# A change to a kernel

A Trainium2 kernel in Tile. Each change is traced through the code before it is run; then its result is given, and at the end why.

## The inputs

From the reference program:

~~~python
D_MODEL = 1024
BATCH = 1
SEQ = 512
DEPTH = 2
HEAD_DIM = 64
MIX_WIDTH = D_MODEL
ATT_Q_HEADS = (MIX_WIDTH // 2) // HEAD_DIM
ATT_KV_HEADS = 2
ATT_GROUP = ATT_Q_HEADS // ATT_KV_HEADS
ATT_WIDTH = ATT_Q_HEADS * HEAD_DIM
ATT_KV_WIDTH = ATT_KV_HEADS * HEAD_DIM
WINDOW = 128
BLOCK = 128
RWKV_HEADS = (MIX_WIDTH // 4) // HEAD_DIM
RWKV_WIDTH = RWKV_HEADS * HEAD_DIM
DECAY_LORA = 64
ICLR_LORA = 64
GATE_LORA = 128
RWKV_GN_EPS = 64e-5
CONV_WIDTH = MIX_WIDTH - ATT_WIDTH - RWKV_WIDTH
CONV_K = 3
ATT_PROJ_WIDTH = ATT_WIDTH + 2 * ATT_KV_WIDTH
RWKV_SIZES = (RWKV_WIDTH, RWKV_WIDTH, RWKV_WIDTH, DECAY_LORA, ICLR_LORA, GATE_LORA)
RWKV_PROJ_WIDTH = 3 * RWKV_WIDTH + DECAY_LORA + ICLR_LORA + GATE_LORA
CONV_PROJ_WIDTH = 3 * CONV_WIDTH
PROJ_WIDTH = ATT_PROJ_WIDTH + RWKV_PROJ_WIDTH + CONV_PROJ_WIDTH
D_FF = 2816
N_MOD = 9
EPS = 1e-6
GRID_W = 64
CTX_LEN = 256
D_MIX = D_MODEL
MLSTM_HEADS = 4
MLSTM_WIDTH = D_MIX // 2
MLSTM_HD = MLSTM_WIDTH // MLSTM_HEADS
def setup_inputs(seed=0):
    out = dict(first_inputs(seed))
    for name, value in second_inputs(seed + 1).items():
        if name != "x":
            out[name + "_2"] = value
    return out
def setup_inputs(seed=0):
    import zlib
    import numpy as np
    out = dict(_drawn_inputs(seed))
    spreads = {}
    factors = {'att_q_gain': 5.88,
     'att_k_gain': 6.168,
     'att_sinks': 10.823,
     'rwkv_w_w2': 8.0,
     'rwkv_a0': 2.925,
     'rwkv_a_w2': 3.176,
     'rwkv_gn_w': 2.806,
     'rwkv_gn_b': 8.0,
     'g_mlstm_norm_2': 12.375,
     'b_dw_2': 8.0,
     'g_conv_ln_2': 12.567,
     'b_conv_ln_2': 33.431,
     'g_post_mix_2': 2.802,
     'g_pre_mlp_2': 2.76,
     'g_post_mlp_2': 2.88}
    for name, (base, spread) in spreads.items():
        noise = np.random.default_rng([zlib.crc32(name.encode()), seed]).standard_normal(out[name].shape)
        drawn = base * np.exp(spread * noise) if base else spread * noise
        out[name] = __import__('jax').numpy.asarray(drawn.astype(out[name].dtype))
    for name, factor in factors.items():
        out[name] = (out[name] * factor).astype(out[name].dtype)
    return out
~~~

## The kernel

This version passes the check below. Parts that the changes do not touch are left out, as marked.

~~~python
import math
from contextlib import ExitStack
import numpy as np
import concourse.bass as bass
import concourse.tile as tile
from concourse import mybir
F32 = mybir.dt.float32
F32R = mybir.dt.float32r
BF16 = mybir.dt.bfloat16
I32 = mybir.dt.int32
AF = mybir.ActivationFunctionType
ALU = mybir.AluOpType
# ... lines 13 to 15 left out
T = 512
# ... lines 17 to 22 left out
GN_EPS = 64e-5
# ... lines 24 to 26 left out
for _l in range(DEPTH):
    _COLW += [(f"g_ffn1{_l}", 8), (f"g_mix{_l}", 8), (f"g_ffn2{_l}", 8), (f"b_ada{_l}", 72),
              (f"qg{_l}", 1), (f"kg{_l}", 1), (f"sink{_l}", 8), (f"mu{_l}", 8), (f"w0{_l}", 2),
              (f"a0{_l}", 2), (f"kk{_l}", 2), (f"ka{_l}", 2), (f"rk{_l}", 2), (f"gnw{_l}", 2),
# ... lines 31 to 52 left out
def _pack(i):
# ... lines 54 to 60 left out
    for l in range(DEPTH):
# ... lines 62 to 69 left out
        for key, name in (("w0", "rwkv_w0"), ("a0", "rwkv_a0"), ("kk", "rwkv_k_k"), ("ka", "rwkv_k_a"),
# ... lines 71 to 140 left out
    same = p[:, None] // 64 == p[None] // 64
# ... lines 142 to 158 left out
class Norm:
    def __init__(self, k, pool, tag, hs, n, gkey, sh, sc):
        self.k, self.pool, self.tag, self.hs, self.n, self.sh = k, pool, tag, hs, n, sh
        self.gs = k.small.tile([128, 8], F32, name="gs", tag="gs")
        k.nc.vector.scalar_tensor_tensor(self.gs, sc, 1.0, k.col(gkey, 0, 8), ALU.add, ALU.mult)
        self.X = None
    def __call__(self, acc, sl):
# ... lines 166 to 171 left out
        for j in range(8):
# ... lines 173 to 175 left out
            if j % 2:
                nc.scalar.activation(t, t, AF.Identity, bias=b, scale=g)
            else:
                nc.vector.tensor_scalar(t, t, g, b, ALU.mult, ALU.add)
            hi, lo = self.X[j]
            nc.scalar.copy(hi[:, sl], t)
            nc.vector.tensor_sub(lo[:, sl], t, hi[:, sl].bitcast(F32))
class Kernel:
# ... lines 184 to 190 left out
        self.wraw = pool("wraw", 2)
        self.whp = pool("whp", 4)
# ... lines 193 to 206 left out
    def col(self, key, j=0, n=1):
        o, w = _OFF[key]
        return self.cols[:, o + j:o + j + n]
# ... lines 210 to 225 left out
    def ada_piece(self, pool, src, b0, key, j0, cbs, names):
        nc = self.nc
        outs = [self.modp.tile([128, 8], F32, name=n, tag=n) for n in names]
        def step(j):
# ... lines 230 to 234 left out
            if j == 7:
                for ot in outs:
                    nc.vector.tensor_add(ot, ot, self.col(key, j0, 8))
# ... lines 238 to 255 left out
        raw = self.wraw.tile([128, 1024], F32, name="raw", tag="raw")
        nc.sync.dma_start(raw[:, :n], src)
        wh = self.whp.tile([128, 1024], F32R, name="wh", tag="wh")
# ... lines 259 to 264 left out
        wh, wl = W
# ... lines 266 to 271 left out
    def sweep(self, panels, segs, consume, head=0, tail=0, done=None):
# ... lines 273 to 280 left out
        groups = [(list(range(head)), segs)] if head else []
        groups += [([p], parts) for p in range(head, np_ - tail)]
        if tail:
            groups.append((list(range(np_ - tail, np_)), segs))
# ... lines 285 to 297 left out
    def split(self, hi, lo, src):
        self.nc.scalar.copy(hi, src)
        self.nc.vector.tensor_sub(lo, src, hi.bitcast(F32))
    def split_new(self, pool, src, tag, n=T, **k):
        hi = pool.tile([128, n], F32R, name=tag + "h", tag=tag, **k)
        lo = pool.tile([128, n], F32R, name=tag + "l", tag=tag, **k)
        self.split(hi, lo, src)
        return hi, lo
# ... lines 306 to 320 left out
    def stat(self, srcs, sel, n, pp):
# ... lines 322 to 324 left out
        pool, tag = pp
# ... lines 326 to 330 left out
    def spread(self, rs, n, w, pp, wp=None):
        nc = self.nc
        pool, tag = pp
        ps = pool.tile([128, 512], F32, name="spr", tag=tag)[:, :n]
        for j in range(n // 128):
            if w == 1:
                lhs = rs[:, j:j + 1].to_broadcast([128, 128])
            else:
                lhs = wp.tile([128, 128], F32, name="wide", tag="wide", bufs=1 if self.own else 2)
                nc.vector.tensor_copy(lhs.rearrange("p (w e) -> p w e", w=w),
                                      rs[:, j * w:(j + 1) * w].unsqueeze(2).to_broadcast([128, w, 128 // w]))
            nc.tensor.matmul(ps[:, j * 128:(j + 1) * 128], lhs, self.ident, start=True, stop=True)
        return ps
    def sq_add(self, acc, src, first):
        nc = self.nc
        if first:
            nc.scalar.activation(acc, src, AF.Square)
        else:
            t = self.tmp.tile([128, T], F32, name="sqt", tag="nt")[:, :src.shape[-1]]
            nc.scalar.activation(t, src, AF.Square)
            nc.vector.tensor_add(acc, acc, t)
    def rms_scale(self, acc, n):
        nc = self.nc
        pp = (self.pmx, "mx")
        st = self.stat([acc], self.meanc, n, pp)
        v = self.scratch("rsv")[:, :n // 128]
        nc.vector.tensor_scalar(v, st[:, :, 0], EPS, None, ALU.add)
        return self.spread(self.rsqrt(v), n, 1, pp)
    def group_rsqrt(self, sq, n, pp, mul, eps):
        st = self.stat([sq], self.c1[:, CI_HS:CI_HS + 2], n, pp)
        v = self.scratch("rsv")[:, :n // 64]
        st = st.rearrange("p j w -> p (j w)")
        if eps is None:
            self.nc.vector.tensor_scalar(v, st, mul, None, ALU.max)
        else:
            self.nc.vector.tensor_scalar(v, st, mul, eps, ALU.mult, ALU.add)
        return self.rsqrt(v)
    def sigmoid(self, dst, src, bias=0.0, scale=-1.0):
        nc = self.nc
        nc.scalar.activation(dst, src, AF.Exp, bias=bias, scale=scale)
        nc.vector.tensor_scalar(dst, dst, 1.0, None, ALU.add)
        nc.vector.reciprocal(dst, dst)
    def ffn(self, l, which, norm, gt, nxt, before=(), ada=()):
# ... lines 374 to 419 left out
    def attention(self, l, ap, Q, kn, v):
        nc = self.nc
        pp = (self.pmy, "my")
        def scales(z):
            sq = self.tmp.tile([128, T], F32, name="asq", tag="nt")
            nc.scalar.activation(sq, z, AF.Square)
            return self.group_rsqrt(sq, T, pp, 1.0 / 64, EPS)
        kg = self.small.tile([128, 1], F32, name="kg", tag="kg")
        nc.vector.tensor_mul(kg, self.col(f"kg{l}"), self.col(f"qg{l}"))
        sp = self.spread(scales(kn), T, 2, pp, ap)
        nc.vector.scalar_tensor_tensor(kn, kn, kg, sp, ALU.mult, ALU.mult)
# ... lines 431 to 437 left out
        for j in range(4):
# ... lines 439 to 443 left out
            for g in range(2):
                rows = slice(64 * g, 64 * g + 64)
                sink = self.col(f"sink{l}", j + 4 * g)
                for tp in range(2):
# ... lines 448 to 453 left out
                        nc.tensor.matmul(ps[:, i, (0 if qt else 128):], q[rows, qt * 128:(qt + 1) * 128],
                                         kn[rows, k0:(qt + 1) * 128], start=True, stop=True)
                    if tp == 0:
                        nc.vector.memset(s[:, 0, 0:128], -BIG)
                        nc.vector.tensor_add(s[:, 0, 128:], ps[:, 0, 128:], mask[:, 128:])
                        nc.vector.tensor_add(s[:, 1], ps[:, 1], mask)
                    else:
                        nc.vector.tensor_add(s, ps, mask.unsqueeze(1).to_broadcast([128, 2, 256]))
                    nc.vector.tensor_reduce(mx, s, AX.X, ALU.max)
                    sc = qs[:, 2 * tp:2 * tp + 2, g]
                    nm = ap.tile([128, 2], F32, name="anm", tag="anm", bufs=3)
                    nc.vector.tensor_mul(nm, mx, sc)
                    nc.vector.tensor_scalar(nm, nm, sink, -1.0, ALU.max, ALU.mult)
                    sm = ap.tile([128, 2, 2], F32, name="asm", tag="asm", bufs=3)
                    for i in range(2):
                        nc.scalar.activation(s[:, i], s[:, i], AF.Exp, bias=nm[:, i:i + 1],
                                             scale=sc[:, i:i + 1], accum_out=sm[:, 0, i:i + 1])
                    nc.scalar.activation(sm[:, 1], nm, AF.Exp, bias=sink)
                    nc.vector.tensor_add(sm[:, 0], sm[:, 0], sm[:, 1])
                    nc.vector.reciprocal(sm[:, 0], sm[:, 0])
                    for i in range(2):
                        nc.vector.tensor_scalar(s[:, i], s[:, i], sm[:, 0, i:i + 1], None, ALU.mult)
                    pt = self.pmy.tile([128, 2, 2, 128], F32, name="pt", tag="my")
                    for i in range(2):
                        for b in range(2):
                            if 2 * tp + i or b:
                                nc.tensor.transpose(pt[:, i, b, :], s[:, i, b * 128:(b + 1) * 128], self.ident)
                    ptt = ap.tile([128, 2, 2, 128], F32, name="ptt", tag="ptt", bufs=2)
                    lo = 0 if tp else 128
                    nc.scalar.copy(flat(ptt)[:, lo:], flat(pt)[:, lo:])
                    for i in range(2):
                        qt = 2 * tp + i
                        bs = [1] if qt == 0 else [0, 1]
                        for n_, b in enumerate(bs):
                            nc.tensor.matmul(po[rows, qt * 128:(qt + 1) * 128], vt[:, qt - 1 + b, rows],
                                             ptt[:, i, b, :], start=n_ == 0, stop=n_ == len(bs) - 1)
            nc.scalar.copy(q, po)
    def rwkv_lora(self, l, rp):
        nc = self.nc
        self.lora = rp.tile([128, 512], F32, name="lora", tag="lora")
        nc.sync.dma_start(self.lora, self.a["lora"][l])
        self.neg = rp.tile([128, 4], F32, name="neg", tag="neg")
        nc.vector.tensor_scalar(self.neg[:, 0:2], self.col(f"w0{l}", 0, 2), -1.0, None, ALU.mult)
        nc.vector.tensor_scalar(self.neg[:, 2:4], self.col(f"a0{l}", 0, 2), -1.0, None, ALU.mult)
        self.chm = rp.tile([128, 256], BF16, name="chm", tag="chm")
        nc.gpsimd.memset(self.chm, 1.0)
        nc.gpsimd.memset(self.chm.rearrange("p (c t) -> p c t", t=64)[:, :, 0:1], 0.0)
        self.idb = rp.tile([128, 64], F32, name="idb", tag="idb")
        for hd in range(2):
            hr = slice(64 * hd, 64 * hd + 64)
            nc.vector.tensor_copy(self.idb[hr], self.ident[hr, hr])
        self.SS = [None, None]
        self.mu1 = rp.tile([128, 8], F32, name="mu1", tag="mu1")
        nc.vector.tensor_scalar(self.mu1, self.col(f"mu{l}", 0, 8), -1.0, 1.0, ALU.mult, ALU.add)
    def shift(self, l, dst, ps, j, sl, last):
        nc = self.nc
        n = sl.stop - sl.start
        mu = self.col(f"mu{l}", j)
        nc.scalar.activation(dst[:, sl], ps, AF.Copy, scale=self.mu1[:, j:j + 1])
        c = sl.start
        nc.vector.scalar_tensor_tensor(dst[:, c + 1:sl.stop], ps[:, 0:n - 1], mu, dst[:, c + 1:sl.stop], ALU.mult, ALU.add)
        if c:
            nc.vector.scalar_tensor_tensor(dst[:, c:c + 1], last, mu, dst[:, c:c + 1], ALU.mult, ALU.add)
        if sl.stop < T:
            nc.scalar.copy(last, ps[:, n - 1:n])
    def rwkv_group(self, l, rp, P, p, hf):
        nc = self.nc
        N = 256
        lora, neg = self.lora, self.neg
        pp = (self.pmx, "mx")
        bd = self.c1[:, CI_BD:CI_BD + 128]
        C4 = lambda z: z.rearrange("p (c t) -> p c t", t=64)
        tl = lambda nm, bufs=2: rp.tile([128, N], F32, name=nm, tag=nm, bufs=bufs)
        ps = lambda nm: self.pmx.tile([128, 512], F32, name=nm, tag="mx")[:, :N]
        pc = slice(p * 128, (p + 1) * 128)
        r, k, v, wa, gd = (P[j][:, N * hf:N * hf + N] for j in (p, 2 + p, 4 + p, 6, 7))
        if p == 0:
            nc.scalar.activation(wa[0:64], wa[0:64], AF.Tanh)
            self.sigmoid(gd, gd)
        RAV = rp.tile([128, 4, 3, 64], F32, name="RAV", tag="RAV", bufs=2)
        BKB = rp.tile([128, 4, 2, 64], F32, name="BKB", tag="BKB", bufs=2)
        pz = ps("pz")
        nc.tensor.matmul(pz, lora[0:64, pc], wa[0:64, :], start=True, stop=True)
        dec = tl("dec")
        self.sigmoid(dec, pz, bias=neg[:, p:p + 1])
        cum = tl("cum")
        nc.vector.tensor_tensor_scan(cum, self.chm, dec, 0.0, ALU.mult, ALU.add)
# ... lines 541 to 556 stand in the diff
        nc.vector.tensor_mul(BKB[:, :, 0, :], C4(kk), C4(ip))
        nc.vector.tensor_scalar(al, al, 1.0, self.col(f"ka{l}", p), ALU.subtract, ALU.mult)
        nc.vector.scalar_tensor_tensor(k, al, 1.0, k, ALU.add, ALU.mult)
# ... lines 560 to 580 stand in the diff
        nc.vector.tensor_mul(yp, yp, r)
        return yp
    def rwkv_chunks(self, rp, p, RAV, BKB, ep, yp):
        nc = self.nc
        cs = range(4)
        idb = self.idb
        hr = [slice(0, 64), slice(64, 128)]
        ot = [slice(64, 128), slice(0, 64)]
        I64 = [self.ident[0:64, 0:64], self.ident[64:128, 64:128]]
        g1m = self.c1[:, CI_G1:CI_G1 + 128].unsqueeze(1).to_broadcast([128, 4, 128])
        G1, BKt, UV = [], [], []
        for hd in range(2):
            pg = self.pmx.tile([128, 4, 128], F32, name="pG1", tag="mx")
            for i, c in enumerate(cs):
                if hd == 0:
                    nc.tensor.matmul(pg[:, i, :], BKB[hr[0], c, :, :], RAV[hr[0], c, 0:2, :], start=True, stop=True)
                else:
                    for z in range(2):
                        nc.tensor.matmul(pg[hr[z], i, :], BKB[hr[1], c, 1 - z, :], RAV[hr[1], c, 0:2, :], start=True, stop=True)
            G = rp.tile([128, 4, 128], F32, name="G1", tag=f"G1{hd}", bufs=2)
            nc.vector.tensor_mul(G, pg, g1m)
            G1.append(G)
            pb = self.pmx.tile([128, 2, 4, 64], F32, name="pbk", tag="mx")
            for i, c in enumerate(cs):
                if hd == 0:
                    nc.tensor.transpose(pb[:, 0, i, :], BKB[hr[0], c, :, :], I64[0])
                    nc.tensor.transpose(pb[:, 1, i, :], RAV[hr[0], c, 1:3, :], I64[0])
                else:
                    for z in range(2):
                        nc.tensor.matmul(pb[hr[z], 0, i, :], BKB[hr[1], c, 1 - z, :], I64[1], start=True, stop=True)
                        nc.tensor.matmul(pb[hr[z], 1, i, :], RAV[hr[1], c, 2 - z, :], I64[1], start=True, stop=True)
            tk = rp.tile([128, 2, 4, 64], F32, name="tk", tag=f"tk{hd}", bufs=2)
# ... lines 613 to 618 stand in the diff
        lvm = lambda n: self.c1[:, CI_LV + 64 * n:CI_LV + 64 * n + 64].unsqueeze(1).to_broadcast([128, 4, 64])
        idb4 = idb.unsqueeze(1).to_broadcast([128, 4, 64])
        TT = rp.tile([128, 4, 64], F32, name="TT", tag="cT", bufs=2)
        Tm = rp.tile([128, 4, 64], F32, name="Tm", tag="cB", bufs=2)
        for n in range(6):
            Lm = rp.tile([128, 4, 64], F32, name="Lm", tag="cC", bufs=2)
            nc.vector.tensor_mul(Lm, LT, lvm(n))
            px = self.pmx.tile([128, 4, 64], F32, name="px", tag="mx")
            for i in range(4):
                for hd in range(2):
                    nc.tensor.matmul(px[hr[hd], i, :], Lm[hr[hd], i, :],
                                     idb[hr[hd], :] if n == 0 else Tm[hr[hd], i, :], start=True, stop=True)
            if n == 0:
# ... lines 632 to 637 stand in the diff
            for i in range(4):
                for hd in range(2):
                    nc.tensor.matmul(pt[hr[hd], 0, i, :], X1[hr[hd], i, :], TT[hr[hd], i, :], start=True, stop=True)
            if n < 5:
                for i in range(4):
                    for hd in range(2):
# ... lines 644 to 655 stand in the diff
                nc.tensor.matmul(px[hr[hd], 0, i, :], TT[hr[hd], i, :], UV[hd][hr[hd], i, :], start=True, stop=True)
                nc.tensor.matmul(px[hr[hd], 1, i, :], TT[hr[hd], i, :], MV[hr[hd], i, :], start=True, stop=True)
        nW = rp.tile([128, 4, 64], F32, name="nW", tag="cD", bufs=2)
# ... lines 659 to 664 stand in the diff
                nc.tensor.matmul(pg[hr[hd], 0, i, :], nW[hr[hd], i, :], BKt[hd][hr[hd], i, :], start=True, stop=True)
                nc.tensor.matmul(pg[hr[hd], 1, i, :], nW[hr[hd], i, :], G1[hd][hr[hd], i, 0:64], start=True, stop=True)
        Gm = rp.tile([128, 4, 64], F32, name="Gm", tag="cB", bufs=2)
# ... lines 668 to 673 stand in the diff
        for i, c in enumerate(cs):
            pS = self.pmx.tile([128, 64], F32, name="pS", tag="mx")
            for hd in range(2):
                some = prev[c] is not None
                if some:
# ... lines 679 to 684 stand in the diff
                some = prev[c] is not None
                if some:
                    nc.tensor.matmul(py[hr[hd], i, :], prev[c][hr[hd], :], Rp[hr[hd], i, :], start=True, stop=False)
                nc.tensor.matmul(py[hr[hd], i, :], UV[hd][:, i, :], G1[hd][:, i, 0:64], start=not some, stop=True)
        nc.scalar.copy(yp.rearrange("p (c t) -> p c t", t=64), py)
    def mix1(self, l, norm, gt, nxt):
        nc, tc, a = self.nc, self.tc, self.a
        wi, wo = a["mixi"][l], a["mixo"][l]
        hg = self.small.tile([128, 8], F32, name="hg", tag="hg")
        nc.vector.tensor_scalar(hg, gt, 1.0, None, ALU.add)
        acc = self.acc()
        X = norm.X
        segs = [("x", X, HA), ("x", X, HB)]
        with ExitStack() as st:
            rp = st.enter_context(tc.tile_pool(name="rp", bufs=1))
            ap = st.enter_context(tc.tile_pool(name="ap", bufs=1))
            self.free("mix1")
            self.rwkv_lora(l, rp)
            P = [rp.tile([128, T], F32, name=f"rin{j}", tag=f"rin{j}") for j in range(8)]
            last = rp.tile([128, 8], F32, name="last", tag="last")
            def take(order):
                def f(p, key, sl, ps):
                    j = order[p]
                    self.shift(l, P[j], ps, j, sl, last[:, j:j + 1])
                return f
            order = [6, 7, 2, 0, 4, 3, 1, 5]
# ... lines 711 to 718 stand in the diff
            def conv(p, key, sl, ps):
                b, k = divmod(p, 3)
                if k == 0:
                    u = us[b] = ap.tile([128, T + 2], F32, name="cu", tag="s", bufs=2)
                    nc.vector.memset(u[:, 0:2], 0.0)
                    nc.scalar.copy(u[:, 2:], ps)
                elif k == 1:
                    u = us[b]
                    nc.vector.tensor_mul(u[:, 2:], u[:, 2:], ps)
                    w = [self.col(f"cw{l}", 3 * b + z) for z in range(3)]
                    ct = ap.tile([128, T], F32, name="ct", tag="ct", bufs=2)
                    nc.vector.tensor_scalar(ct, u[:, 0:T], w[0], None, ALU.mult)
                    nc.vector.scalar_tensor_tensor(ct, u[:, 1:T + 1], w[1], ct, ALU.mult, ALU.add)
                    nc.vector.scalar_tensor_tensor(ct, u[:, 2:T + 2], w[2], ct, ALU.mult, ALU.add)
                    cv.append(ct)
                else:
                    nc.vector.tensor_mul(cv[b], cv[b], ps)
            self.sweep([wi[14 + 2 * k + b] for b in range(2) for k in (1, 2, 0)], full, conv)
            qkv = {}
            def att(p, key, sl, ps):
                j = (4, 5, 0, 1, 2, 3)[p]
                if j == 4:
                    t = ap.tile([128, T], F32, name="kn", tag="kn")
                elif j == 5:
                    t = ap.tile([128, T], F32, name="v", tag="s", bufs=2)
                else:
                    t = ap.tile([128, T], F32, name="q", tag="q", bufs=4)
                nc.scalar.copy(t, ps)
                qkv[j] = t
            self.sweep([wi[j] for j in (4, 5, 0, 1, 2, 3)], full, att)
            self.own = ap
            self.attention(l, ap, [qkv[j] for j in range(4)], qkv[4], qkv[5])
            self.own = None
            Z = [self.split_new(self.xp, y, "x") for y in [qkv[j] for j in range(4)] + cv]
            def out(m, key, sl, ps):
                nc.vector.scalar_tensor_tensor(self.h[m][:, sl], ps, hg[:, m:m + 1], self.h[m][:, sl], ALU.mult, ALU.add)
            self.sweep([wo[m] for m in range(8)], [("x", Z, slice(0, T))], out)
            follow = nxt()
            W = [self.loadw(a["mixr"][l][z]) for z in range(2)]
            for hf, sl in ((0, HA), (1, HB)):
                Zh = []
                for p in range(2):
                    hi, lo = (rp.tile([128, 256], F32R, name="zr", tag=t, bufs=2) for t in (("dec", "cum"), ("al", "kk"))[p])
                    self.split(hi, lo, Zr[hf, p])
                    Zh.append((hi, lo))
                for m in range(8):
                    ps = self.pmm.tile([128, 512], F32, name="mm", tag="mm")[:, :256]
                    self.mm3(ps, W[m // 4], Zh, slice(0, 256), (m % 4) * 256)
                    out(m, "x", sl, ps)
                    self.sq_add(acc[:, sl], self.h[m][:, sl], m == 0)
                follow(acc, sl)
        return follow
    def block1(self):
        nc, a = self.nc, self.a
        with ExitStack() as st:
            self.psum(st, pmm=2, pmx=3, pmy=3)
            one1 = st.enter_context(self.tc.tile_pool(name="one1", bufs=1))
            self.c1 = one1.tile([128, CI_END], F32, name="c1", tag="c1")
            self.mods, self.mods2, self.adab = {}, {}, 3
            M = self.mods
            mk = lambda g, l, i: lambda: Norm(self, self.xp, "x", self.h, T, f"{g}{l}", M[l, i], M[l, i + 1])
            acc0 = self.acc()
            def first():
                n = mk("g_ffn1", 0, 0)()
                for sl in (HA, HB):
                    n(acc0, sl)
                return n
            def start(pool):
                cb = self.cond_rows(pool, 0)
                nc.sync.dma_start(self.cols, a["cols"])
                for i in (1, 0):
                    M[0, i] = self.ada_piece(pool, a["ada"][0], 8 * i, "b_ada0", 8 * i, [cb], [f"mod{i}"])[0]
                self.spare()
                for j in range(8):
                    nc.sync.dma_start(self.h[j], a["x"][j])
                    for sl in (HA, HB):
                        self.sq_add(acc0[:, sl], self.h[j][:, sl], j == 0)
                nc.sync.dma_start(self.c1, a["c1"])
                M[0, 2] = self.ada_piece(pool, a["ada"][0], 16, "b_ada0", 16, [cb], ["mod2"])[0]
            for l in range(DEPTH):
                more = [lambda pool, l=l: self.ada1(pool, [(l, i) for i in (4, 3, 5, 7, 6, 8)])]
                n = self.ffn(l, 1, first if l == 0 else (lambda: follow), lambda: M[l, 2], mk("g_mix", l, 3),
                             before=[start] if l == 0 else (), ada=more)
                n = self.mix1(l, n, M[l, 5], mk("g_ffn2", l, 6))
                if l + 1 < DEPTH:
                    more = [lambda pool, l=l: self.ada1(pool, [(l + 1, i) for i in (1, 0, 2)])]
                    nx = mk("g_ffn1", l + 1, 0)
                else:
                    more = [lambda pool: self.ada2(pool, 0)]
                    nx = self.enter2
                follow = self.ffn(l, 2, lambda n=n: n, lambda: M[l, 8], nx, ada=more)
        return follow
    def psum(self, st, **bufs):
        for k, n in bufs.items():
            setattr(self, k, st.enter_context(self.tc.tile_pool(name=k, bufs=n, space=PSUM)))
    def gates(self, mp, ps, bias, n, m0, gM):
        nc = self.nc
        nt = n // 128
        tl = lambda nm, tag: mp.tile([128, T], F32, name=nm, tag=tag)[:, :n]
        G, A, F = tl("gG", "q512"), tl("gA", "k512"), tl("gF", "V512")
        RT = mp.tile([128, T], F32, name="gR", tag="qE", bufs=2)[:, :n]
        nc.scalar.activation(G, ps, AF.Identity, bias=bias)
        nc.scalar.activation(A, G, AF.Abs)
        nc.scalar.activation(A, A, AF.Exp, scale=-1.0)
        nc.scalar.activation(A, A, AF.Ln, bias=1.0)
        nc.vector.scalar_tensor_tensor(A, G, 0.0, A, ALU.min, ALU.subtract)
        nc.gpsimd.memset(RT, 0.0)
        M = gM[:, :n]
        for r, step in ((0, 1), (64, -1)):
            a, b = slice(r, r + 4), slice(r + 32, r + 36)
            nc.vector.tensor_tensor_scan(F[a, ::step], self.onesP[b, 0:1].to_broadcast([4, n]), A[b, ::step],
                                         0.0, ALU.mult, ALU.add)
            nc.vector.tensor_sub(RT[a], G[a], F[a])
            nc.vector.tensor_tensor_scan(M[a, ::step], RT[a, ::step], RT[a, ::step],
                                         0.0 if m0 is None else m0[a, :], ALU.max, ALU.max)
            nc.vector.scalar_tensor_tensor(RT[b], F[a], -1.0, M[a], ALU.mult, ALU.subtract)
        pt = self.pmx.tile([128, 512], F32, name="gT", tag="mx")[:, :n].rearrange("p (j e) -> p j e", e=128)
        for j in range(nt):
            nc.tensor.transpose(pt[:, j, :], RT[:, j * 128:(j + 1) * 128], self.ident)
        tag = f"gC{nt}"
        gc = mp.tile([128, nt, 4, 4], F32, name=tag, tag=tag)
        for j in range(nt):
            nc.vector.tensor_copy(gc[:, j], pt[:, j, :].rearrange("p (q e) -> p q e", e=32)[:, :, 0:4])
        em = mp.tile([128, nt, 2, 4], F32, name="em", tag=f"em{nt}")
        for j in range(nt):
            nc.scalar.activation(em[:, j], gc[:, j, 1:4:2, :], AF.Exp)
# ... lines 845 to 855 left out
    def conv3(self, dst, ps, w, n):
        nc = self.nc
        nc.scalar.activation(dst, ps, AF.Copy, scale=w[1])
# ... lines 859 to 877 left out
    def mlstm_head(self, mp, hd, q, k, V1, gt, state, sig, gcol, n):
# ... lines 879 to 882 left out
        for d, r in enumerate((0, 64) if n == T else (32, 96)):
# ... lines 884 to 891 left out
            for j in range(nt):
# ... lines 893 to 898 left out
                nc.scalar.activation(di, dm[:, j, :], AF.Exp, bias=bias, scale=-1.0)
                if w > 128:
                    mo = mb[:, (j + 1) * 128:] if d == 0 else mb[:, :j * 128]
                    nc.scalar.activation(oi, mo, AF.Exp, bias=bias, scale=-1.0)
            Es.append(spans)
            if state is not None:
                CT, m0b = state
                x = mp.tile([128, T], F32, name="qE", tag="qE", bufs=2)[:, :n]
                nc.scalar.activation(x, mb, AF.Exp, bias=m0b[:, d, hd:hd + 1], scale=-1.0)
# ... lines 908 to 944 left out
    def conv_module(self, mp, l, us, ys, n):
        nc = self.nc
        for b in range(2):
            w = lambda k: self.col(f"dw{l}", 31 * b + k)
            nc.vector.tensor_scalar(ys[b], us[b][:, 0:n], w(0), self.col(f"bdw{l}", b), ALU.mult, ALU.add)
# ... lines 950 to 954 left out
        sq = []
        for b in range(2):
            nc.vector.scalar_tensor_tensor(ys[b], pm, -1.0 / 256, ys[b], ALU.mult, ALU.add)
            t = self.tmp.tile([128, T], F32, name="csq", tag="nt")[:, :n]
            nc.scalar.activation(t, ys[b], AF.Square)
            sq.append(t)
        st = self.stat(sq, self.onesP[:, 0:2], n, (self.pmx, "mx"))
        v = self.scratch("rsv")[:, :n // 128]
        nc.vector.tensor_scalar(v, st[:, :, 0], 1.0 / 256, EPS, ALU.mult, ALU.add)
        sp = self.spread(self.rsqrt(v), n, 1, (self.pmx, "mx"))
        for b in range(2):
            nc.vector.tensor_mul(ys[b], ys[b], sp)
            nc.vector.tensor_scalar(ys[b], ys[b], self.col(f"gln{l}", b), self.col(f"bln{l}", b), ALU.mult, ALU.add)
# ... lines 968 to 970 left out
    def fourier(self, mp, zs, tab, n):
# ... lines 972 to 974 left out
        GH = []
        for b in range(2):
            hi = mp.tile([128, 4, 256], F32R, name="GHh", tag="GH", bufs=4)
            lo = mp.tile([128, 4, 256], F32R, name="GHl", tag="GH", bufs=4)
            for j in range(nt):
                ps = self.pmx.tile([128, 512], F32, name="pf", tag="mx")[:, 0:256]
                nc.tensor.matmul(ps, zs[b][:, j * 128:(j + 1) * 128], cs, start=True, stop=True)
                nc.scalar.copy(hi[:, j, :], ps)
                nc.vector.tensor_sub(lo[:, j, :], ps, hi[:, j, :].bitcast(F32))
            GH.append((hi, lo))
        py = [self.pmx.tile([128, 512], F32, name="pY", tag="mx")[:, :n] for b in range(2)]
        for j in range(nt):
            th, tlo = self.loadw(tab[j])
            for b in range(2):
                hi, lo = GH[b]
                for z in range(2):
                    g = slice(128 * z, 128 * z + 128)
                    t = slice(n * z, n * z + n)
                    nc.tensor.matmul(py[b], lo[:, j, g], th[:, t], start=j == 0 and z == 0, stop=False)
                    nc.tensor.matmul(py[b], hi[:, j, g], tlo[:, t], start=False, stop=False)
                    nc.tensor.matmul(py[b], hi[:, j, g], th[:, t], start=False, stop=j == nt - 1 and z == 1)
        for b in range(2):
            nc.scalar.copy(zs[b], py[b])
    def mix2(self, l, NX, NC, gx, gc, nxt):
# ... lines 999 to 1007 left out
        with ExitStack() as st:
            mst = st.enter_context(ExitStack())
            mp = mst.enter_context(tc.tile_pool(name="mp", bufs=1))
# ... lines 1011 to 1032 left out
            bg = self.col(f"bg{l}")
# ... lines 1034 to 1049 left out
            nc.vector.tensor_scalar(kc, self.col(f"qkc{l}", 12, 12), 128 ** -0.5, None, ALU.mult)
            for hd in range(4):
# ... lines 1052 to 1067 left out
                def q_in(p, key, sl, ps):
                    n = SZ[key]
                    Q[key] = mp.tile([128, n], F32, name=f"q{n}", tag=f"q{n}")
                    self.conv3(Q[key], ps, [self.col(f"qkc{l}", 3 * hd + z) for z in range(3)], n)
# ... lines 1072 to 1075 left out
                gm = self.col(f"gm{l}", hd)
# ... lines 1077 to 1098 left out
    def post(self, l, what, O, po, gx, gc, follow):
        nc = self.nc
        G, acc = {}, {}
        for key, gate in (("x", gx), ("c", gc)):
            if gate is not None:
                G[key] = self.small.tile([128, 8], F32, name="gg", tag="gg")
                nc.vector.tensor_mul(G[key], gate, self.col(f"g_post_{what}{l}", 0, 8))
# ... lines 1106 to 1122 left out
    def mlp2(self, l, NX, NC, gx, gc, nxt, ada=()):
        nc, tc, a = self.nc, self.tc, self.a
        w1, w2 = a["m1"][l], a["m2"][l]
        with ExitStack() as st:
# ... lines 1127 to 1137 left out
            for pi, kc in enumerate(pieces):
# ... lines 1139 to 1141 left out
                def up(p, key, sl, ps):
# ... lines 1143 to 1145 left out
                    hi, lo = hid[key][p]
                    self.split(hi[:, sl], lo[:, sl], t)
# ... lines 1148 to 1209 left out
def kernel(**inputs):
    import concourse.bacc as _bacc
    import concourse.tile as _tile
    from concourse.bass_utils import run_bass_kernel_spmd as _run
# ... lines 1214 to 1223 left out
~~~

## The check

Each version is built for the chip and then run in the instruction-level simulator with its race detector on. The run must end, and the outputs must be finite and agree with the reference within bounds. A version can fail by a data race, a semaphore race, a deadlock, NaN or inf, wrong values, a read of memory that it has not written, or a refusal by the build. The simulator fills memory that was never written with NaN and refuses most reads of bytes that still belong to an earlier tile. Tile gives a tile its slot at its first write; tiles of one tag take their slots in the order in which the code first writes them, while other ready work may be reordered; a deadlock over slots is found when the kernel is built.

## Change 1, to the kernel above

~~~diff
--- before.py
+++ after.py
@@ -541,16 +541,19 @@
         ep = rp.tile([128, 4, 65], F32, name="ep", tag="ep", bufs=2)
         nc.vector.memset(ep[:, :, 0:1], 1.0)
         nc.scalar.activation(ep[:, :, 1:65], C4(cum), AF.Exp, scale=-EXPH)
-        ip = tl("dec")
+        ip = cum
         nc.scalar.activation(ip, cum, AF.Exp, scale=EXPH)
+        yield
         pa = ps("pa")
         nc.tensor.matmul(pa, lora[64:128, pc], wa[64:128, :], start=True, stop=True)
         al = tl("al")
         self.sigmoid(al, pa, bias=neg[:, 2 + p:3 + p])
-        sq = tl("cum")
-        nc.scalar.activation(sq, k, AF.Square, scale=self.col(f"kk{l}", p))
-        sp = self.spread(self.group_rsqrt(sq, N, pp, 1e-24, None), N, 2, pp, rp)
+        yield
         kk = tl("kk")
+        nc.scalar.activation(kk, k, AF.Square, scale=self.col(f"kk{l}", p))
+        y = self.group_rsqrt(kk, N, pp, 1e-24, None)
+        yield
+        sp = self.spread(y, N, 2, pp, rp)
         nc.vector.scalar_tensor_tensor(kk, k, self.col(f"kk{l}", p), sp, ALU.mult, ALU.mult)
         nc.vector.tensor_mul(RAV[:, :, 1, :], C4(kk), ep[:, :, 0:64])
         nc.vector.tensor_mul(kk, kk, al)
@@ -560,21 +563,27 @@
         nc.vector.tensor_mul(BKB[:, :, 1, :], C4(k), C4(ip))
         nc.vector.tensor_mul(RAV[:, :, 0, :], C4(r), ep[:, :, 1:65])
         nc.scalar.copy(RAV[:, :, 2, :], C4(v))
+        yield
         nc.vector.scalar_tensor_tensor(al, r, self.col(f"rk{l}", p), k, ALU.mult, ALU.mult)
         pb = ps("pb")
         nc.tensor.matmul(pb, bd, al, start=True, stop=True)
         nc.vector.tensor_mul(v, v, pb)
+        yield
         pg = ps("pg")
         nc.tensor.matmul(pg, lora[:, 256 + p * 128:256 + (p + 1) * 128], gd, start=True, stop=True)
         nc.scalar.copy(r, pg)
         yp = tl("yp", 4)
-        self.rwkv_chunks(rp, p, RAV, BKB, ep, yp)
+        yield
+        yield from self.rwkv_chunks(rp, p, RAV, BKB, ep, yp)
+        yield
         pm = ps("pm")
         nc.tensor.matmul(pm, bd, yp, start=True, stop=True)
         nc.vector.scalar_tensor_tensor(yp, pm, -1.0 / 64, yp, ALU.mult, ALU.add)
-        sq = tl("cum")
-        nc.scalar.activation(sq, yp, AF.Square)
-        sp = self.spread(self.group_rsqrt(sq, N, pp, 1.0 / 64, GN_EPS), N, 2, pp, rp)
+        yield
+        nc.scalar.activation(k, yp, AF.Square)
+        y = self.group_rsqrt(k, N, pp, 1.0 / 64, GN_EPS)
+        yield
+        sp = self.spread(y, N, 2, pp, rp)
         nc.vector.tensor_mul(yp, yp, sp)
         nc.vector.tensor_scalar(yp, yp, self.col(f"gnw{l}", p), self.col(f"gnb{l}", p), ALU.mult, ALU.add)
         nc.vector.tensor_add(yp, yp, v)
@@ -613,6 +622,7 @@
             nc.scalar.copy(tk, pb)
             BKt.append(tk[:, 0])
             UV.append(tk[:, 1])
+            yield
         LT = rp.tile([128, 4, 64], F32, name="LT", tag="cA", bufs=2)
         for hd in range(2):
             nc.vector.tensor_copy(LT[hr[hd]], G1[hd][hr[hd], :, 64:128])
@@ -632,6 +642,7 @@
                 nc.vector.tensor_sub(TT, idb4, Lm)
                 nc.vector.tensor_sub(Tm, idb4, px)
                 continue
+            yield
             X1 = rp.tile([128, 4, 64], F32, name="X1", tag="cD", bufs=2)
             nc.scalar.copy(X1, px)
             pt = self.pmx.tile([128, 2, 4, 64], F32, name="pt2", tag="mx")
@@ -644,12 +655,14 @@
                         nc.tensor.matmul(pt[hr[hd], 1, i, :], TT[hr[hd], i, :], X1[hr[hd], i, :], start=True, stop=True)
                 nc.vector.tensor_sub(Tm, Tm, pt[:, 1])
             nc.vector.tensor_sub(TT, TT, pt[:, 0])
+            yield
         pmv = self.pmx.tile([128, 4, 64], F32, name="pmv", tag="mx")
         for i in range(4):
             for hd in range(2):
                 nc.tensor.matmul(pmv[hr[hd], i, :], G1[hd][ot[hd], i, 64:128], UV[hd][ot[hd], i, :], start=True, stop=True)
         MV = rp.tile([128, 4, 64], F32, name="MV", tag="cC", bufs=2)
         nc.scalar.copy(MV, pmv)
+        yield
         px = self.pmx.tile([128, 2, 4, 64], F32, name="pX", tag="mx")
         for i in range(4):
             for hd in range(2):
@@ -659,6 +672,7 @@
         nc.vector.tensor_scalar(nW, px[:, 0], -1.0, None, ALU.mult)
         for hd in range(2):
             nc.scalar.mul(UV[hd][hr[hd]], px[hr[hd], 1], -1.0)
+        yield
         pg = self.pmx.tile([128, 2, 4, 64], F32, name="pGR", tag="mx")
         for i in range(4):
             for hd in range(2):
@@ -668,6 +682,7 @@
         nc.vector.tensor_add(Gm, pg[:, 0], idb4)
         Rp = rp.tile([128, 4, 64], F32, name="Rp", tag="cA", bufs=2)
         nc.vector.tensor_add(Rp, pg[:, 1], RAV[:, :, 0, :])
+        yield
         SS = rp.tile([128, 4, 64], F32, name="SS", tag="SS", bufs=3)
         prev = [self.SS[p]] + [SS[:, c, :] for c in range(3)]
         self.SS[p] = SS[:, 3, :]
@@ -679,6 +694,7 @@
                     nc.tensor.matmul(pS[hr[hd], :], Gm[hr[hd], i, :], prev[c][hr[hd], :], start=True, stop=False)
                 nc.tensor.matmul(pS[hr[hd], :], BKt[hd][:, i, :], UV[hd][:, i, :], start=not some, stop=True)
             nc.vector.tensor_scalar(SS[:, c, :], pS, ep[:, c, 64:65], None, ALU.mult)
+            yield
         py = self.pmx.tile([128, 4, 64], F32, name="py", tag="mx")
         for i, c in enumerate(cs):
             for hd in range(2):
@@ -711,8 +727,14 @@
             self.sweep([wi[6 + j] for j in order], segs, take(order), head=GRP)
             Zr = {}
             for hf in range(2):
-                for p in range(2):
-                    Zr[hf, p] = self.rwkv_group(l, rp, P, p, hf)
+                live = {p: self.rwkv_group(l, rp, P, p, hf) for p in range(2)}
+                while live:
+                    for p in list(live):
+                        try:
+                            next(live[p])
+                        except StopIteration as e:
+                            Zr[hf, p] = e.value
+                            del live[p]
             cv = []
             us = {}
             full = [("x", X, slice(0, T))]
~~~

### Trace

1. Hunks in order.
- Hunk 1: `ip = cum` replaces a second `dec` tile. `kk` now holds the square, in place of a second `cum` tile. `y` from `group_rsqrt` is held across a `yield`, and several yields are added.
- Hunk 2: more yields, `yield from self.rwkv_chunks(...)`, and `k` (half of `P[2+p]`) holds the square of `yp`. `y` crosses a yield again.
- Hunk 3: a yield after each `hd` of the G1/tk loop (tags `G10`, `G11`, `tk0`, `tk1`, PSUM `mx`).
- Hunk 4: a yield between the `px` matmuls and `X1`, for n of 1 to 5.
- Hunk 5: yields after each n, and after `MV` (tag `cC`).
- Hunk 6: a yield after `nW` (tag `cD`) and the `UV` rewrite.
- Hunk 7: a yield after `Gm` (`cB`) and `Rp` (`cA`), before `SS` (tag `SS`, `bufs=3`).
- Hunk 8: a yield after each of the four `SS[:, c, :]` writes.
- Hunk 9: the driver steps p=0 and p=1 alternately within one `hf`.

2. Generator mechanics. `rwkv_group` ends with `return yp`, which arrives as `e.value`, so `Zr[hf, p]` still gets the tile. `rwkv_chunks` yields and returns nothing, which `yield from` accepts. The loop iterates over `list(live)`, so `del` is safe. p=0 runs its first segment before p=1, so the in-place Tanh on `wa` and the sigmoid on `gd` still precede p=1's reads of `wa` and `gd` in code order.

3. Does `ip = cum` destroy anything? `ep` reads `cum` with `scale=-EXPH` first, then `nc.scalar.activation(ip, cum, AF.Exp, scale=EXPH)` runs elementwise in place. No later line reads the cumulative sum itself; `ip` feeds the two `BKB` products. Values agree with before. `dec` is needed only up to the scan. Tags `dec`, `cum`, `al` and `kk` each have one tile per group and two slots, so both groups fit.

4. Does the square in `kk` use the right `k`? It is taken before `scalar_tensor_tensor(k, al, 1.0, k, ...)`, as before. `kk` is then overwritten by a write that does not read the square, after `stat` consumed it; Tile orders that write after the read. In the tail, `k` is last read by the `al` product with `rk`, so squaring `yp` into `k` costs nothing. The other half of `P[2+p]` is untouched.

5. `y` across a yield: p=1 runs its `rsqrt` before p=0's `spread` reads `y`, so two results live together. The bodies of `scratch` and `rsqrt` are left out, so the slot count there cannot be formed. It stays open.

6. PSUM `pmx` has three slots under `mx`. Which tiles cross a yield? `px` at n of 1 to 5 does: p=0's `px` and p=1's `px` live together, then p=0 copies to `X1`, frees one, and allocates `pt2`. The peak is three at most. The `pa`, `pb`, `pg`, `pm`, `pmv`, `pX` and `pGR` tiles are consumed in their own segment.

7. SBUF chunk tags with two slots. `cA`: LT0, LT1, Rp0, Rp1; each LT is last read by the n=5 `Lm` product, ahead of both Rp writes. `cB`: Tm0, Tm1, Gm0, Gm1, likewise; `Tm` ends at the n=5 matmuls. `cC`: `Lm` tiles die in their own segment, and MV0 and MV1 make two. `cD`: `X1` dies in its segment; nW0 and nW1 make two. `cT`, `G1*`, `tk*`, `RAV`, `BKB` and `ep` have one per group. `yp` has four slots for four tiles. All close by count.

8. `SS` has `bufs=3`. How many live at once? Name the tiles by write order: a (hf=0, p=0), b (hf=0, p=1), c (hf=1, p=0), d (hf=1, p=1). `prev = [self.SS[p]] + [SS[:, c, :] for c in range(3)]`, then `self.SS[p] = SS[:, 3, :]`. In hf=0 `prev[0]` is `None`; in hf=1 it is `a[:, 3, :]` for p=0 and `b[:, 3, :]` for p=1.

The last reader of `a` is not the pS matmul at i=0. After all four steps comes `nc.tensor.matmul(py[hr[hd], i, :], prev[c][hr[hd], :], Rp[...], ...)`, which at i=0 reads `prev[0]`, that is `a`. So `a` is released only after p=0's `py` matmuls in hf=1, and `b` after p=1's.

9. Run hf=1 at this point. p=0, i=0: `pS` accumulates, and `SS[:, 0, :]` is the first write of c, taking the third slot. Yield. p=1, i=0: its `pS` matmuls run, and its `tensor_scalar` is the first write of d. Slots hold a, b and c; d must have a released slot. In the old order p=0 had finished `py` before d's first write, so `a` was gone. Now four tiles are needed in three slots.

10. Can reordering rescue it by running p=0 ahead to `py`? That needs c's slices 1 and 2, because `py` at i=3 reads `prev[3]`, which is `c[:, 2, :]`. Those come through `pS` tiles of tag `mx`, first written in code order: p0 i1, p1 i1, p0 i2, p1 i2, and so on, then `py`. p0's i=1 tile can be written. p1's i=1 tile has as its first write a matmul with `prev[1]`, which is `d[:, 0, :]`. That waits for d's write, hence for d's slot. p0's i=2 tile stands behind it in the tag order, so it is not written either. Then `py` of p=0 never issues.

The ring is: d waits for the release of `a` (or b, or c); `a` waits for `py` of p=0; that `py` stands behind p1's i=1 `pS`; that waits for d. Releasing b needs p=1's `py`, which needs d as well. Releasing c needs the same p=0 `py`. No slot is freed.

11. Could hf=0 fail earlier? There `prev[0]` is `None`, and only a and b are allocated, with one slot spare. The ring closes first in layer 0, hf=1, and since `rp` is a new pool per layer, no earlier tile matters.

12. Weighing. The arithmetic and the remaining printed tag counts hold. The `scratch` result is unresolved, and if short it would be the same kind of failure. The `SS` shortage depends only on printed lines and the in-order first writes of a tag, so it occurs on every schedule and is met when the kernel is built. The forecast is a slot deadlock on tag `SS`.

Verdict before the run: it deadlocks (chance of passing: 4 in 100).

### Result

The version deadlocked.

~~~text
DeadlockException: Deadlock detected!
Tile SS_5147 (needed by I-5153, InstTensorScalarPtr from kernel.py::696) is waiting for a slot of tag 'SS' (without tag= or offset=, a tile's tag is its name) of pool 'rp' (bufs=3); all of that tag's slots are held by SS_4328, SS_4333, SS_5140.
Tile wh_6922 (needed by I-6924, InstTensorCopy from kernel.py::260) is waiting for a slot of tag 'wh' (without tag= or offset=, a tile's tag is its name) of pool 'whp' (bufs=4); all of that tag's slots are held by wh_6536, wh_6542, wh_6910, wh_6916.
Tile raw_7168 (needed by I-7169, InstDMACopy from kernel.py::257) is waiting for a slot of tag 'raw' (without tag= or offset=, a tile's tag is its name) of pool 'wraw' (bufs=2); all of that tag's slots are held by raw_6920, raw_6926.
If the tiles on a line above must be live at the same time, raise bufs= for their tag or give some of them another tag.
  line 1242, in kernel: with _tile.TileContext(nc) as tc:
~~~

## Trying a fix

Steps 8 to 10 found this fault: SS_5147 is the trace's d, while SS_4328, SS_4333 and SS_5140 are a, b and c, filling the `bufs=3` of tag SS. The wh_6922 and raw_7168 lines are likely later loads stalled behind it. Four live tiles need four slots.

~~~diff
--- before.py
+++ after.py
@@ -684,5 +684,5 @@
         nc.vector.tensor_add(Rp, pg[:, 1], RAV[:, :, 0, :])
         yield
-        SS = rp.tile([128, 4, 64], F32, name="SS", tag="SS", bufs=3)
+        SS = rp.tile([128, 4, 64], F32, name="SS", tag="SS", bufs=4)
         prev = [self.SS[p]] + [SS[:, c, :] for c in range(3)]
         self.SS[p] = SS[:, 3, :]
~~~

A layer writes exactly four SS tiles into its own `rp` pool, so with four slots none waits for a release and the ring cannot form. The patch costs 1 KiB per partition, and the free SBUF space cannot be summed from the printed lines; that is the main risk. The message names no scratch tile, so the held `y` results likely fit. A later shortage hidden by this stop remains possible but unlikely. Chance of passing: 86 in 100.

The patched version was refused by the build.

~~~text
ValueError: Not enough space for pool "ap" with 25.09375 kb per partition, max_allocated=0 in MemoryType.SB. There was 24.28125 kb per partition left
  Pool allocated at kernel.py:716
  line 1243, in kernel: build(tc, args)
  line 1229, in build: with ExitStack() as ctx:
~~~

### A second try, on top of the first

The first cause stands: no SS deadlock is reported, because the build now stops earlier, at pool allocation. The patch fell short on space. Pool `ap` needs 25.09375 KiB per partition and 24.28125 are left, a shortage of 0.8125. The fourth SS slot, 4 * 64 * 4 bytes, took 1 KiB; without it 25.28125 were left. A repair must return at least 0.8125 KiB without giving any crossing tile fewer slots than it needs. `dec` has two 1 KiB slots, but after `ip = cum` it lives only from its sigmoid to the scan, with no `yield` between, so one slot suffices. Only the `zr` tiles also use that tag; they can take `cA`, whose two slots have the same size and whose last `Rp` is read by `py` before `Zr` is complete.

~~~diff
--- before.py
+++ after.py
@@ -535,5 +535,5 @@
         pz = ps("pz")
         nc.tensor.matmul(pz, lora[0:64, pc], wa[0:64, :], start=True, stop=True)
-        dec = tl("dec")
+        dec = tl("dec", 1)
         self.sigmoid(dec, pz, bias=neg[:, p:p + 1])
         cum = tl("cum")
@@ -781,5 +781,5 @@
                 Zh = []
                 for p in range(2):
-                    hi, lo = (rp.tile([128, 256], F32R, name="zr", tag=t, bufs=2) for t in (("dec", "cum"), ("al", "kk"))[p])
+                    hi, lo = (rp.tile([128, 256], F32R, name="zr", tag=t, bufs=2) for t in (("cA", "cum"), ("al", "kk"))[p])
                     self.split(hi, lo, Zr[hf, p])
                     Zh.append((hi, lo))
~~~

Minus one 1 KiB `dec` slot and plus one SS slot, `rp` returns to its earlier total, leaving 25.28125 KiB for the 25.09375 of `ap`. The second group's `dec` waits only for the first group's scan, which needs nothing from the second, so no ring forms. The `zr` tiles start in `cA` after every `Rp` reader in code order. The remaining risk is a later slot shortage that the SS ring hid, since this build never reached scheduling. Chance of passing: 90 in 100.

The patched version passed the check.

The pass confirms that four `SS` slots close the ring and that the returned 1 KiB lets pool `ap` fit; the patched version was not run on a chip. The patch cures the fault for the check and keeps the interleaving. It gives up one overlap: the second group's `dec` waits for the first group's scan. The `cA` hunk was not tested alone. With the `zr` tiles in `cA`, giving `dec` the tag `al` would likely save its remaining slot too, since each group first writes `al` after its scan; that was not run.

## Why change 1 failed

A tile holds its slot until its last use, and tiles of one tag take slots in the order of their first writes; the check states the second rule. In the passing kernel `bufs=3` sufficed because `for p in range(2)` ran p=0 through `py` before p=1's first `SS` write.

The runs showed a second limit: every slot costs its tile's bytes in each partition, and a pool opened later must fit in what remains. The kernel with change 1 had 0.1875 KiB to spare when `ap` was opened, less than one more `SS` slot, so the fourth slot had to be paid for elsewhere; the patch took the space from a tag with a slot that no crossing tile needs.

On a chip. The build stops while the instructions are being ordered, so no program exists and nothing reaches a chip.

The trace in hindsight. The forecast was right. Steps 8 to 10 decided it, and they hold: the hf=0 tiles live until `py`, four tiles meet three slots, and the `mx` order blocks p=0 from running ahead.

Step 1 is loose in "yields after each n": n=0 takes `continue`, so that yield runs only for n of 1 to 5. The deduction does not use it.

Step 5 rested on left-out lines (`scratch`, `rsqrt`). That doubt is settled: no such tile appears in the message, and the patched version still carries `y` across the yield. The PSUM and other tag counts of steps 6 and 7 hold on recount.

To carry over. When sequential calls become interleaved generators, recount each tag's live tiles across the yields, including state carried from the previous pass until its last reader. Then check whether that reader can run ahead, given the first-write order of every tag it depends on. Before adding a slot, look for one that no tile carries across a yield, because the space may be spent.
